# A change to a kernel

A Trainium2 kernel in raw Bass. Each change is traced through the code before it is run; then its result is given, and at the end why.

## The inputs

From the reference program:

~~~python
D_MODEL = 1024
BATCH = 1
SEQ = 512
DEPTH = 1
GRID_W = 64
CTX_LEN = 256
NA_HEADS = 8
NA_HEAD_DIM = 64
NA_WIDTH = NA_HEADS * NA_HEAD_DIM
NA_KH = 8
NA_KW = 16
NA_QB_W = 16
NA_KB_W = NA_QB_W + NA_KW
NA_NCB = GRID_W // NA_QB_W
HG_HEADS = 4
HG_DK = 128
HG_WIDTH = HG_HEADS * HG_DK
HG_CHUNK = 64
MIX_WIDTH = NA_WIDTH + HG_WIDTH
IN_COLS = 3 * NA_WIDTH + 5 * HG_WIDTH
PEER_HEADS = 8
PEER_NKEYS = 128
PEER_EXPERTS = PEER_NKEYS * PEER_NKEYS
PEER_TOPK = 16
PEER_DQ = 256
PEER_BLOCK = 128
N_MOD = 6
EPS = 1e-6
SB_HEADS = 8
SB_HEAD_DIM = 64
SB_WIDTH = SB_HEADS * SB_HEAD_DIM
MLA_HEADS = 8
MLA_NOPE_DIM = 64
MLA_ROPE_DIM = 32
MLA_V_DIM = 64
MLA_Q_RANK = 384
MLA_KV_RANK = 256
MLA_WIDTH = MLA_HEADS * MLA_V_DIM
MLA_QK_DIM = MLA_NOPE_DIM + MLA_ROPE_DIM
Q_BLOCK = 128
ROPE_BASE = 10000.0
SPLITS = (SB_WIDTH, SB_WIDTH, SB_WIDTH, SB_WIDTH,
          MLA_Q_RANK, MLA_KV_RANK, MLA_ROPE_DIM, MLA_WIDTH,
          D_MODEL, D_MODEL)
IN_WIDTH = int(sum(SPLITS))
def setup_inputs(seed=0):
    out = dict(first_inputs(seed))
    for name, value in second_inputs(seed + 1).items():
        if name != "x":
            out[name + "_2"] = value
    return out
def setup_inputs(seed=0):
    import zlib
    import numpy as np
    out = dict(_drawn_inputs(seed))
    spreads = {}
    factors = {'ctx': 2.833,
     'b_mod': 5.407,
     'norm1': 5.118,
     'norm2': 3.796,
     'na_rpb': 8.0,
     'hg_lb': 5.201,
     'hg_norm': 6.613,
     'b_ada_2': 8.0,
     'norm_gain_2': 8.0,
     'q_norm_gain_2': 8.0,
     'w_uq_2': 6.682,
     'kv_norm_gain_2': 8.0,
     'w_ukv_2': 3.224,
     'w_branch_b_2': 3.332,
     'final_norm_gain_2': 2.773}
    for name, (base, spread) in spreads.items():
        noise = np.random.default_rng([zlib.crc32(name.encode()), seed]).standard_normal(out[name].shape)
        drawn = base * np.exp(spread * noise) if base else spread * noise
        out[name] = jnp.asarray(drawn.astype(out[name].dtype))
    for name, factor in factors.items():
        out[name] = (out[name] * factor).astype(out[name].dtype)
    return out
~~~

## The kernel

This version passes the check below. Parts that the changes do not touch are left out, as marked.

~~~python
from contextlib import ExitStack
import numpy as np
import concourse.bass as bass
from concourse import mybir
F32 = mybir.dt.float32
F32R = mybir.dt.float32r
U32 = mybir.dt.uint32
I32 = mybir.dt.int32
ALU = mybir.AluOpType
ACT = mybir.ActivationFunctionType
AX = mybir.AxisListType
P = 128
D = 1024
T = 512
C = 256
KT = D // P
NH, DH = 8, 64
# ... lines 18 to 49 left out
        self.act, self.dve, self.after_act, self.after_dve, self.before = act, dve, after_act, after_dve, before
# ... lines 51 to 79 left out
    k.at = {name: i for i, (name, _) in enumerate(s)}
# ... lines 81 to 97 left out
def modulation(k, pe, name, rhs, at, width, tiles=range(4)):
# ... lines 99 to 107 left out
def phase_project(k):
    nc, ps = k.nc, k.ps
    with ExitStack() as ctx:
# ... lines 111 to 198 left out
        def _(pool):
# ... lines 200 to 202 left out
            pool.affine_select(out=k.ident[:], in_=k.zeros[:, 0:P], compare_op=ALU.not_equal, fill=1.0, base=0,
                               pattern=[[-1, P]], channel_multiplier=1).then_inc(consts, 1)
        @block.vector
        def _(dve):
# ... lines 207 to 210 left out
            dve.tensor_tensor(lbt[:, 0, :], lb0, lbt[:, 2, :], ALU.subtract).then_inc(lbs, 1)
            dve.tensor_tensor(lbt[:, 1, :], lb1, lbt[:, 2, :], ALU.subtract).then_inc(lbs, 1)
# ... lines 213 to 235 left out
            b16 = col(k, "b_mod", 0, 16).unsqueeze(2).to_broadcast([P, 16, 2])
            link(dve.tensor_tensor(m1[:], ps[:, 7, 0:32].rearrange("p (j s) -> p j s", s=2), b16, ALU.add))
            g8 = col(k, "norm1").unsqueeze(2).to_broadcast([P, 8, 2])
# ... lines 239 to 315 left out
def phase_neighbourhood(k):
# ... lines 317 to 319 left out
    N = len(items)
    variant = [0, 1, 1, 2]
    with ExitStack() as ctx:
        def sb(name, shape, dt=F32):
            return ctx.enter_context(nc.sbuf_tensor(name, shape, dt))
        toep = sb("toep", [P, ROWS, NH, KB + QB])
        bias = sb("bias", [P, 3, ROWS, NH, KB])
# ... lines 327 to 345 left out
        def _(pool):
            pool.wait_ge(loaded, 16 * (ROWS + 1))
            for v, off in enumerate((16, 8, 0)):
                pool.tensor_tensor(bias[:, v].rearrange("p a h m -> p (a h) m"),
                                   toep[:, :, :, off:off + KB].rearrange("p a h m -> p (a h) m"),
                                   mask[:, v, :].unsqueeze(1).to_broadcast([P, ROWS * NH, KB]),
# ... lines 352 to 444 left out
def phase_hgrn(k):
# ... lines 446 to 448 left out
    with ExitStack() as ctx:
# ... lines 450 to 481 left out
        def totals(pre, s, d):
# ... lines 483 to 485 left out
            return [x[:, :, at:at + 1].to_broadcast([P, HG * T // (2 * m), m]) for x in (a, b)]
# ... lines 487 to 529 left out
        def _(dve):
# ... lines 531 to 548 left out
            for d in range(2):
# ... lines 550 to 552 left out
                for s in range(10):
# ... lines 554 to 564 left out
                    if s <= LEV:
                        for half in range(2):
# ... lines 567 to 569 left out
                            if s == 0:
                                if d and half == 0:
                                    dve.wait_ge(av, HG)
                                ins = dve.tensor_tensor(dst, src, k.ident[:].unsqueeze(1).to_broadcast([P, 8, P]),
                                                        ALU.mult)
                            else:
                                dve.wait_ge(level_cp, n_mm(d, s - 1, half))
                                ins = dve.copy_predicated(
                                    dst, pred[:, d, s - 1, :].unsqueeze(1).to_broadcast([P, 8, P]), src)
# ... lines 579 to 730 left out
    def wait(self, eng, tiles=None):
        eng.wait_ge(self.done, self.t0 + (self.tiles if tiles is None else tiles))
def phase_route(k):
# ... lines 734 to 739 left out
    with ExitStack() as ctx:
# ... lines 741 to 785 left out
        def _(pool):
# ... lines 787 to 790 left out
            for u in range(UNITS):
# ... lines 792 to 796 left out
                for i in range(2):
                    pool.wait_ge(eqs, 2 * u + i + 1)
                    p4 = pick[:, u % 2, i].rearrange("p (h c) a -> p h c a", h=UP)
                    pool.tensor_tensor(p4, p4, indf[:, i::2, :].unsqueeze(2).to_broadcast([P, UP, TOPK, TOPK]),
                                       ALU.mult).then_inc(picked, 1)
        @block.vector
        def _(dve):
# ... lines 804 to 818 left out
            for u in range(UNITS):
# ... lines 820 to 839 left out
                link(dve.tensor_tensor(c4, val[:, 0::2, :].unsqueeze(3).to_broadcast([P, UP, TOPK, TOPK]),
                                       val[:, 1::2, :].unsqueeze(2).to_broadcast([P, UP, TOPK, TOPK]), ALU.add))
# ... lines 842 to 859 left out
                for i in range(2):
                    dve.tensor_tensor(pick[:, u % 2, i], half[:, i, :].unsqueeze(2).to_broadcast([P, UP * TOPK, TOPK]),
                                      io16[:].unsqueeze(1).to_broadcast([P, UP * TOPK, TOPK]),
# ... lines 863 to 866 left out
            dve.tensor_tensor(g, top[:], top[:, :, :, 0:1].to_broadcast([P, TT, PH, TOPK]), ALU.subtract)\
# ... lines 868 to 872 left out
            dve.tensor_tensor(g, g, small[:, 1].unsqueeze(3).to_broadcast([P, TT, PH, TOPK]), ALU.mult)\
# ... lines 874 to 903 left out
        def _(pe):
# ... lines 905 to 940 left out
            for i in range(6):
                modulation(k, pe, f"ada{i}", col(k, "c_2").unsqueeze(2), 96 + 4 * i, 1)
# ... lines 943 to 950 left out
def phase_spread(k):
# ... lines 952 to 956 left out
    with ExitStack() as ctx:
# ... lines 958 to 975 left out
        def _(dve):
            def body(o, half, i, n):
                for q in range(G // B):
                    dve.wait_ge(mixed, n * Q + (q + 1) * (B // 4))
                    for one, which in ((one2, 1), (one1, 0)):
                        last = dve.tensor_tensor(one[:, q * B:(q + 1) * B, :],
                                                 k.iota[:].unsqueeze(1).to_broadcast([P, B, P]),
                                                 k.selT[:, which, bass.ds(n * G + q * B, B)].unsqueeze(2)
                                                 .to_broadcast([P, B, P]), ALU.is_equal)
# ... lines 985 to 988 left out
        def _(pool):
            def body(o, half, i, n):
                for q in range(G // B):
                    pool.wait_ge(equal, n * (G // B) + (q + 1))
                    pool.tensor_tensor(one1[:, q * B:(q + 1) * B, :], one1[:, q * B:(q + 1) * B, :],
                                       k.selT[:, 2, bass.ds(n * G + q * B, B)].unsqueeze(2)
                                       .to_broadcast([P, B, P]), ALU.mult).then_inc(built, 1)
# ... lines 996 to 1021 left out
        def _(sp):
# ... lines 1023 to 1028 left out
            with sp.Fori(0, T // (2 * TB)) as o:
                for half in range(2):
                    sp.wait_ge(evac, o * (2 * Q * NI) + (Q * NI * (half + 1) + Q))
                    sp.dma_start(k.gates[:, bass.ds(o * 2 + half, 1)], gs[half][:].unsqueeze(1))\
# ... lines 1033 to 1037 left out
def split_low(eng, low, x, high):
    return eng.tensor_tensor(low, x, high.bitcast(F32), ALU.subtract)
# ... lines 1040 to 1044 left out
def phase_experts(k):
    nc, ps = k.nc, k.ps
    GE = EXPERT_TILES
    NG = NKEYS // GE
    with ExitStack() as ctx:
# ... lines 1050 to 1052 left out
        u_high, u_low = [sb(f"u_{x}", [P, 2, KT * GE * P], F32R) for x in ("high", "low")]
        v_high, v_low = [sb(f"v_{x}", [P, 2, GE, D], F32R) for x in ("high", "low")]
# ... lines 1055 to 1057 left out
        w_high, w_low = [sb(f"w_{x}", [P, 2, GE, T], F32R) for x in ("high", "low")]
        h_high, h_low = [sb(f"h_{x}", [P, KT, T], F32R) for x in ("high", "low")]
# ... lines 1060 to 1095 left out
        def _(pe):
# ... lines 1097 to 1106 left out
            def down(i, b, first=False):
                pe.wait_ge(v_split, i * 2 + (b + 1))
                pe.wait_ge(w_split, i * 2 + (b + 1))
                for n in range(KT):
                    if not (first and n < 4):
                        pe.wait_ge(added, i * (2 * KT) + (KT * b + n - 3))
                    for j in range(GE):
                        at = slice(n * P, (n + 1) * P)
                        last = matmul_split(pe, ps[:, 4 + n % 4, :], (v_high[:, b, j, at], v_low[:, b, j, at]),
                                            (w_high[:, b, j, :], w_low[:, b, j, :]), j == 0, j == GE - 1)
# ... lines 1117 to 1129 left out
        def _(act):
# ... lines 1131 to 1146 left out
            def high_w(i, b):
# ... lines 1148 to 1150 left out
                split_high(act, w_high[:, b], w[:, b]).then_inc(w_hi, 1)
# ... lines 1152 to 1196 left out
        def _(dve):
# ... lines 1198 to 1209 left out
            def low_w(i, b):
                dve.wait_ge(w_hi, i * 2 + (b + 1))
                split_low(dve, w_low[:, b], w[:, b], w_high[:, b]).then_inc(w_split, 1)
# ... lines 1213 to 1240 left out
NOPE, ROPE, VD = 64, 32, 64
QKD = NOPE + ROPE
PIECE = 1024
RAWS = 3
SPLITS = 2
def second_tiles():
    tiles, pieces = [], []
    def piece(name, i, kinds):
# ... lines 1249 to 1251 left out
    for i in range(3):
        piece("cq", i, [("cq", i)])
    for i in range(2):
        piece("ckv", i, [("ckv", i)])
    piece("rot", 0, [("rot", 0)])
    piece("swp", 0, [("swp", 0)])
    for name in ("sq", "sk", "sv"):
        for i in range(4):
            piece(name, i, [(name, i)])
    projected = len(tiles)
    for h in range(NH):
        piece("uq", h, [("uqm", h), ("uqs", h)])
    for i in range(2):
        piece("kn", i, [("kn", 4 * i + j) for j in range(4)])
    piece("kv", 0, [("kv", t) for t in range(4)])
    for i in range(4):
        piece("sz", i, [("sz", i)])
    for i in range(8):
        piece("ga", i, [("ga", i)])
    for i in range(4):
        piece("bra", i, [("bra", 2 * i), ("bra", 2 * i + 1)])
    attended = len(tiles)
    for i in range(4):
        piece("mz", i, [("mz", i)])
    for i in range(8):
        piece("gb", i, [("gb", i)])
    for i in range(4):
        piece("brb", i, [("brb", 2 * i), ("brb", 2 * i + 1)])
    for i in range(8):
        piece("wo", i, [("wo", i)])
    return tiles, pieces, projected, attended
TILES2, PIECES2, PROJECTED, ATTENDED = second_tiles()
BY_ACT = {"cq", "ckv", "sq", "sk", "uqm", "kn", "kv", "sz", "ga", "mz", "gb"}
BY_DVE = {"rot", "swp", "uqm", "uqs", "sz", "bra", "mz", "brb", "wo"}
FIRST2 = [j for j in range(len(TILES2)) if j == 0 or TILES2[j][2] != TILES2[j - 1][2]]
def last_tile(piece):
    return max(j for j, t in enumerate(TILES2) if t[2] == piece)
def tile_no(kind, n):
    return next(j for j, t in enumerate(TILES2) if t[0:2] == (kind, n))
def read_by(kinds, upto):
    return sum(t[0] in kinds or (t[0] == "sv" and t[1] == 3 and kinds is BY_ACT) for t in TILES2[:upto])
def piece_of(f, name, i):
# ... lines 1294 to 1303 left out
    def swapped(w):
        return np.concatenate([w[:, ROPE // 2:], w[:, :ROPE // 2]], axis=1)
    at = {"cq": 2048, "ckv": 2432, "sq": 0, "sk": 512, "sz": 1536, "mz": 2720, "ga": 3232, "gb": 4256}
# ... lines 1307 to 1313 left out
    elif name == "uq":
        w = f["w_uq_2"][0][:, i * QKD:(i + 1) * QKD]
        got = np.concatenate([among(w, 0), among(swapped(w[:, NOPE:]), NOPE)], axis=1)
    elif name in ("kn", "kv"):
        w = f["w_ukv_2"][0].reshape(-1, NH, NOPE + VD)
        if name == "kn":
            got = np.concatenate([among(w[:, 4 * i + j, :NOPE], 0) for j in range(4)], axis=1)
        else:
            got = blocks(w[:, :, NOPE:].reshape(-1, NH * VD))
# ... lines 1323 to 1331 left out
    pe.matmul(out, wh, ml, start=False, stop=False)
    return pe.matmul(out, wl, mh, start=False, stop=stop)
def second_block(k):
    nc, ps = k.nc, k.ps
    R = slice(NOPE, QKD)
    TT = T // P
    items = [(kind, h, i) for kind in ("stick", "soft") for h in range(NH) for i in range(TT)]
    N = len(items)
    TB = (6, 7)
    with ExitStack() as ctx:
        def sb(name, shape, dt=F32):
            return ctx.enter_context(nc.sbuf_tensor(name, shape, dt))
        raw = sb("w2_raw", [P, RAWS, PIECE])
        whi, wlo = sb("w2_high", [P, SPLITS, PIECE], F32R), sb("w2_low", [P, SPLITS, PIECE], F32R)
        hhi, hlo = sb("h2_high", [P, KT, T], F32R), sb("h2_low", [P, KT, T], F32R)
        Q = sb("sqkv", [P, 12, T])
        M = sb("mqkv", [P, 20, T])
        ghi, glo = sb("g2_high", [P, 5, T], F32R), sb("g2_low", [P, 5, T], F32R)
        w = sb("at_w", [P, 3, T])
        rest = sb("at_rest", [P, 2, T])
        prod = sb("at_prod", [P, T])
        pT = sb("at_wT", [P, 2, T])
        nmax, sums = sb("at_nmax", [P, N]), sb("at_sums", [P, N, 2])
        cmask = sb("causal_mask", [P, 2, P])
        so, mo = sb("stick_out", [P, 4, T]), sb("soft_out", [P, 4, T])
        sig = sb("gate_tmp", [P, T])
        sinT, cosT = sb("sinT", [P, T]), sb("cosT", [P, T])
        a3, rope_cols = sb("f_gain", [P, 8]), sb("rope_cols", [P, 2])
        sq, sk, sv = Q[:, 0:4], Q[:, 4:8], Q[:, 8:12]
        merged = Q[:, 0:8]
        mq, mk, mv = M[:, 0:8], M[:, 8:16], M[:, 16:20]
        full, squares, rt = M[:, 0:8], M[:, 8:16], M[:, 16]
        cq, ckv, rtq, rtkv = M[:, 0:3], M[:, 3:5], M[:, 6], M[:, 7]
        gsq = [M[:, 16 + t] if t < 4 else M[:, 5] for t in range(5)]
        gate_b = M[:, 0:8]
        k_pe, rope_x, rope_s = so[:, 0], mo[:, 0], mo[:, 1]
        pos_i, turns = mo[:, 2].bitcast(I32), mo[:, 3]
        raw_in = k.sem("w2_loaded", RAWS)
        w_high, w_low = k.sem("w2_highs"), k.sem("w2_lows")
        tile_mm, act_read, dve_read = k.sem("t2_mm"), k.sem("t2_act_read"), k.sem("t2_dve_read")
        rope_in, angles, sines, f_chain = k.sem("rope_loaded"), k.sem("rope_angles"), k.sem("rope_sines"), k.sem("f_dve_chain")
        n_sq, n_sum, n_eps, n_root, n_y, t_high, t_low = (k.sem(f"n2_{x}") for x in (
            "squared", "summed", "mean", "rooted", "scaled", "highs", "lows"))
        kpe_done, mk_rot = k.sem("k_pe_ready"), k.sem("mk_rot_ready")
        made, scored, masked, acted = k.sem("causal_masks"), k.sem("at_scored"), k.sem("at_masked"), k.sem("at_acted")
        ready, turned, turned_sb, summed, stored = (k.sem("at_ready"), k.sem("at_turned"), k.sem("at_turned_sb"),
                                                    k.sem("at_summed"), k.sem("at_stored"))
        chain_at, gated, m_done = k.sem("at_dve_chain"), k.sem("gate_done"), k.sem("merged_ready")
        o_done, out_stored = k.sem("out_done"), k.sem("out_stored")
        G0, O0 = KT, KT + 5
        GATE0, MERGED0 = KT + 5, KT + 13
        block = ctx.enter_context(nc.Block())
        def weights(j, block0, n, rows=P):
            p = TILES2[j][2] % SPLITS
            return [(whi[:, p, (block0 + t) * P:(block0 + t) * P + rows], wlo[:, p, (block0 + t) * P:(block0 + t) * P + rows])
                    for t in range(n)]
        def width(n):
            return (items[n][2] + 1) * P
        early, late = list(range(PROJECTED, tile_no("sz", 0))), list(range(tile_no("sz", 0), ATTENDED))
        fill = {n: [] for n in range(N + 4)}
        for x, j in enumerate(early):
            fill[1 + x * 31 // len(early)].append(j)
        for x, j in enumerate(late):
            fill[N // 2 + 4 + x * (N // 2 - 4) // len(late)].append(j)
        @block.sync
        def _(sp):
            sp.dma_start(pos_i[R], k.dram["positions"].to_broadcast([ROPE, T])).then_inc(rope_in, 16)
            sp.dma_start(rope_cols[R], k.dram["rope_cols"]).then_inc(rope_in, 16)
            for i in range(len(PIECES2)):
                if i >= RAWS:
                    sp.wait_ge(w_low, i - RAWS + 1)
                sp.dma_start(raw[:, i % RAWS, :], k.dram["w2"][i]).then_inc(raw_in[i % RAWS], 16)
            o = k.out.rearrange("(k p) t -> p k t", p=P)
            for n in range(0, KT, 2):
                sp.wait_ge(o_done, n + 2)
                sp.dma_start(o[:, n:n + 2, :], full[:, n:n + 2, :]).then_inc(out_stored, 16)
            sp.wait_ge(out_stored, 16 * (KT // 2))
        @block.gpsimd
        def _(pool):
            for j, base in enumerate((0, 1)):
                pool.affine_select(out=cmask[:, j, :], in_=k.zeros[:, 0:P], compare_op=ALU.is_gt, fill=NEG,
# ... lines 1413 to 1420 stand in the diff
                pe.wait_ge(n_sq, t + 1)
                last = pe.matmul(ps[:, 5, :], k.ones[:], squares[:, t, :], start=t == 0, stop=t == KT - 1)
            last.then_inc(n_sum, 1)
            def banks_free(j):
                before = [x for x in range(j) if TILES2[x][0] != "sv"]
                if len(before) >= 2:
                    x = before[-2] + 1
                    if n := read_by(BY_ACT, x):
                        pe.wait_ge(act_read, n)
                    if n := read_by(BY_DVE, x):
                        pe.wait_ge(dve_read, n)
                return TB[len(before) % 2]
            def tile(j):
                kind, n, piece = TILES2[j]
                if j in FIRST2:
                    pe.wait_ge(w_low, piece + 1)
                if kind == "sv":
                    for tt in range(TT):
                        for t in range(2):
                            cut = slice(t * 512, (t + 1) * 512)
                            kt, rows = 2 * n + t, slice(tt * P, (tt + 1) * P)
                            last = split3(pe, ps[:, tt, :], (hhi[:, kt, rows], hlo[:, kt, rows]),
                                          (whi[:, piece % SPLITS, cut], wlo[:, piece % SPLITS, cut]), kt == 0, kt == KT - 1)
                    last.then_inc(tile_mm, 1)
                    return
                bank = banks_free(j)
                out = ps[:, bank, :]
                if kind == "kv":
                    rows = slice(n * P, (n + 1) * P)
                    for t in range(2):
                        cut = slice(t * 512, (t + 1) * 512)
                        last = split3(pe, out, (ghi[:, 3 + t, rows], glo[:, 3 + t, rows]),
                                      (whi[:, piece % SPLITS, cut], wlo[:, piece % SPLITS, cut]), t == 0, t == 1)
                    last.then_inc(tile_mm, 1)
                    return
                if kind in ("uqm", "uqs"):
                    if j == PROJECTED:
                        pe.wait_ge(t_low, G0 + 5)
                    w3, src = weights(j, 3 * (kind == "uqs"), 3), [(ghi[:, t, :], glo[:, t, :]) for t in range(3)]
                elif kind == "kn":
                    w3, src = weights(j, 2 * (n % 4), 2), [(ghi[:, 3 + t, :], glo[:, 3 + t, :]) for t in range(2)]
                elif kind in ("bra", "brb"):
                    if n == 0:
                        pe.wait_ge(t_low, GATE0 + (4 if kind == "bra" else 8))
                    w3, src = weights(j, 4 * (n % 2), 4), [(ghi[:, t, :], glo[:, t, :]) for t in range(4)]
                elif kind == "wo":
                    w3, src = weights(j, 0, KT), [(hhi[:, t, :], hlo[:, t, :]) for t in range(KT)]
                else:
                    w3, src = weights(j, 0, KT), [(hhi[:, t, :], hlo[:, t, :]) for t in range(KT)]
                for t in range(len(w3)):
                    if j == 0:
                        pe.wait_ge(t_low, t + 1)
                    if j == tile_no("wo", 0):
                        pe.wait_ge(t_low, MERGED0 + t + 1)
                    last = split3(pe, out, w3[t], src[t], t == 0, t == len(w3) - 1)
                last.then_inc(tile_mm, 1)
            def scores(n):
                kind, h, i = items[n]
                if n >= 2:
                    pe.wait_ge(acted, n - 1)
                if n == 0:
                    pe.wait_ge(act_read, read_by(BY_ACT, PROJECTED))
                if n == N // 2:
                    pe.wait_ge(act_read, read_by(BY_ACT, tile_no("sz", 0)))
                    pe.wait_ge(dve_read, read_by(BY_DVE, tile_no("sz", 0)))
                    pe.wait_ge(mk_rot, 1)
                if kind == "stick":
                    a, hp = DH * (h % 2), h // 2
                    q, key = sq[a:a + DH, hp], sk[a:a + DH, hp]
                else:
                    q, key = mq[0:QKD, h], mk[0:QKD, h]
                pe.matmul(ps[:, n % 2, 0:width(n)], q[:, i * P:(i + 1) * P], key[:, 0:width(n)], start=True,
                          stop=True).then_inc(scored, 1)
            def turn(n):
                pe.wait_ge(ready, n + 1)
                if n >= 2:
                    pe.wait_ge(turned_sb, n - 1)
                for j in range(items[n][2] + 1):
                    last = pe.transpose(ps[:, 2 + n % 2, j * P:(j + 1) * P], w[:, n % 3, j * P:(j + 1) * P], k.ident[:])
                last.then_inc(turned, 1)
# ... lines 1501 to 1518 left out
            for n in range(N + 4):
# ... lines 1520 to 1525 left out
                for j in fill[n]:
                    tile(j)
            for j in range(ATTENDED, len(TILES2)):
                tile(j)
                kind, n, _ = TILES2[j]
# ... lines 1531 to 1538 left out
        def _(act):
            def high(i):
                act.wait_ge(raw_in[i % RAWS], 16 * (i // RAWS + 1))
                if i >= SPLITS:
                    act.wait_ge(tile_mm, last_tile(i - SPLITS) + 1)
                act.activation(whi[:, i % SPLITS, :], raw[:, i % RAWS, :], ACT.Copy).then_inc(w_high, 1)
            def evac(j):
                kind, n, piece = TILES2[j]
# ... lines 1547 to 1554 left out
                before = [x for x in range(j) if TILES2[x][0] != "sv"]
# ... lines 1556 to 1566 left out
                elif kind == "kn":
                    act.activation(mk[0:NOPE, n, :], bank[0:NOPE], ACT.Copy).then_inc(act_read, 1)
# ... lines 1569 to 1577 left out
                        act.wait_ge(gated, c)
                    act.activation(sig[:], bank, ACT.Sigmoid).then_inc(act_read, 1)
                    act.wait_ge(gated, c + 1)
                    act.activation(ghi[:, n, :], (mo if kind == "mz" else so)[:, n, :], ACT.Copy).then_inc(t_high, 1)
            def exps(n):
                kind, h, i = items[n]
                W = width(n)
                act.wait_ge(masked, n + 1)
                if n >= 3:
                    act.wait_ge(turned, n - 2)
                if kind == "stick":
                    if n >= 2:
                        act.wait_ge(ready, n - 1)
                    act.activation(w[:, n % 3, 0:W], ps[:, n % 2, 0:W], ACT.Sigmoid)
                    act.activation(rest[:, n % 2, 0:W], ps[:, n % 2, 0:W], ACT.Sigmoid, scale=-1.0).then_inc(acted, 1)
                else:
                    act.activation(w[:, n % 3, 0:W], ps[:, n % 2, 0:W], ACT.Exp, scale=QKD ** -0.5,
                                   bias=nmax[:, n:n + 1], accum_out=sums[:, n, 0:1]).then_inc(acted, 1)
            def turned_out(n):
                act.wait_ge(turned, n + 1)
                if n >= 2:
                    act.wait_ge(summed, n - 1)
                act.activation(pT[:, n % 2, 0:width(n)], ps[:, 2 + n % 2, 0:width(n)], ACT.Copy).then_inc(turned_sb, 1)
            for t in range(KT):
                act.activation(squares[:, t, :], k.xT[:, t, :], ACT.Square).then_inc(n_sq, 1)
            high(0)
            act.wait_ge(angles, 2)
            act.activation(sinT[R], sinT[R], ACT.Sin).then_inc(sines, 1)
            act.activation(cosT[R], cosT[R], ACT.Sin).then_inc(sines, 1)
            act.wait_ge(n_eps, 1)
            act.activation(rt, rt, ACT.Sqrt).then_inc(n_root, 1)
            for t in range(KT):
                act.wait_ge(n_y, t + 1)
                act.activation(hhi[:, t, :], full[:, t, :], ACT.Identity, bias=k.ada[:, t:t + 1]).then_inc(t_high, 1)
            for j in range(PROJECTED):
                kind, n, piece = TILES2[j]
                if j in FIRST2:
                    high(piece + 1)
                evac(j)
                if (kind, n) == ("ckv", 1):
                    act.wait_ge(act_read, read_by(BY_ACT, j + 1))
                    for t in range(5):
                        act.activation(gsq[t], M[:, t, :], ACT.Square).then_inc(n_sq, 1)
                if (kind, n) == ("sq", 2):
                    for x, root in enumerate((rtq, rtkv)):
                        act.wait_ge(n_eps, x + 2)
                        act.activation(root, root, ACT.Sqrt).then_inc(n_root, 1)
                if kind == "sk":
                    for t in ((0, 1), (2,), (3,), (4,))[n]:
                        act.wait_ge(n_y, G0 + t + 1)
                        act.activation(ghi[:, t, :], M[:, t, :], ACT.Copy).then_inc(t_high, 1)
            for n in range(N + 4):
                if n < N:
                    exps(n)
                for j in fill[n]:
                    if j in FIRST2:
                        high(TILES2[j][2] + 1)
                if 0 <= n - 2 < N:
                    turned_out(n - 2)
                for j in fill[n - 1] if n else []:
                    evac(j)
            for j in fill[N + 3]:
                evac(j)
            for j in range(ATTENDED, len(TILES2)):
                kind, n, piece = TILES2[j]
                if j in FIRST2 and piece + 1 < len(PIECES2):
                    high(piece + 1)
                evac(j)
                if kind == "brb":
                    act.wait_ge(m_done, n + 1)
                    act.activation(hhi[:, n, :], merged[:, n, :], ACT.Copy).then_inc(t_high, 1)
                if kind == "wo":
                    act.wait_ge(dve_read, read_by(BY_DVE, j + 1))
                    act.activation(squares[:, n, :], k.xT[:, n, :], ACT.Square).then_inc(n_sq, 1)
            act.wait_ge(n_eps, 4)
            act.activation(rt, rt, ACT.Sqrt).then_inc(n_root, 1)
            for t in range(KT):
                act.wait_ge(n_y, O0 + t + 1)
                act.activation(full[:, t, :], full[:, t, :], ACT.Copy,
                               scale=col(k, "final_norm_gain_2", t, t + 1)).then_inc(o_done, 1)
# ... lines 1658 to 1667 stand in the diff
                    return
                before = [x for x in range(j) if TILES2[x][0] != "sv"]
                bank = ps[:, TB[len(before) % 2], :]
                dve.wait_ge(tile_mm, j + 1)
                if kind in ("rot", "uqm"):
                    dve.tensor_tensor(rope_x[R], bank[R], cosT[R], ALU.mult).then_inc(dve_read, 1)
                    dve.wait_ge(dve_read, read_by(BY_DVE, j + 1))
                elif kind in ("swp", "uqs"):
                    dve.tensor_tensor(rope_s[R], bank[R], sinT[R], ALU.mult).then_inc(dve_read, 1)
                    dve.wait_ge(dve_read, read_by(BY_DVE, j + 1))
                    if kind == "swp":
                        dve.tensor_tensor(k_pe[R], rope_x[R], rope_s[R], ALU.add).then_inc(kpe_done, 1)
                    else:
                        link(dve.tensor_tensor(mq[R, n, :], rope_x[R], rope_s[R], ALU.add))
                elif kind in ("sz", "mz"):
                    o = (mo if kind == "mz" else so)[:, n, :]
                    c = n + 4 * (kind == "mz")
                    dve.wait_ge(act_read, read_by(BY_ACT, j + 1))
                    dve.tensor_tensor(sig[:], bank, sig[:], ALU.mult).then_inc(dve_read, 1)
                    dve.wait_ge(dve_read, read_by(BY_DVE, j + 1))
                    dve.tensor_tensor(o, o, sig[:], ALU.mult).then_inc(gated, 1)
                    dve.wait_ge(t_high, GATE0 + c + 1)
                    dve.tensor_tensor(glo[:, n, :], o, ghi[:, n, :].bitcast(F32), ALU.subtract).then_inc(t_low, 1)
                elif kind == "bra":
                    dve.wait_ge(act_read, read_by(BY_ACT, tile_no("ga", n) + 1))
                    dve.tensor_tensor(merged[:, n, :], bank, merged[:, n, :], ALU.mult).then_inc(dve_read, 1)
                elif kind == "brb":
                    dve.wait_ge(act_read, read_by(BY_ACT, tile_no("gb", n) + 1))
                    dve.tensor_tensor(gate_b[:, n, :], bank, gate_b[:, n, :], ALU.mult).then_inc(dve_read, 1)
                    dve.wait_ge(dve_read, read_by(BY_DVE, j + 1))
                    dve.tensor_tensor(merged[:, n, :], merged[:, n, :], gate_b[:, n, :], ALU.add).then_inc(m_done, 1)
                    dve.wait_ge(t_high, MERGED0 + n + 1)
                    dve.tensor_tensor(hlo[:, n, :], merged[:, n, :], hhi[:, n, :].bitcast(F32), ALU.subtract)\
                       .then_inc(t_low, 1)
                else:
                    dve.scalar_tensor_tensor(k.xT[:, n, :], bank, k.ada[:, 16 + n:17 + n], k.xT[:, n, :], ALU.mult,
                                             ALU.add).then_inc(dve_read, 1)
            def rope_angles():
                a, b, c = turns[R], sinT[R], cosT[R]
                dve.wait_ge(rope_in, 32)
                link(dve.tensor_copy(b, pos_i[R]))
                link(dve.tensor_scalar(b, b, rope_cols[R, 0:1], None, ALU.mult))
                link(dve.tensor_scalar(a, b, 1.0 / (2 * np.pi), None, ALU.mult))
                link(dve.tensor_scalar(a, a, 12582912.0, 12582912.0, ALU.add, ALU.subtract))
                for part in TWO_PI:
                    link(dve.scalar_tensor_tensor(b, a, -part, b, ALU.mult, ALU.add))
                link(dve.tensor_scalar(c, b, np.pi / 2, None, ALU.add))
                link(dve.tensor_scalar(a, c, PI_DOWN, -2 * np.pi, ALU.is_gt, ALU.mult))
                link(dve.tensor_tensor(c, c, a, ALU.add))
                dve.tensor_scalar(b, b, PI_DOWN, -PI_DOWN, ALU.min, ALU.max).then_inc(angles, 1)
                dve.tensor_scalar(c, c, PI_DOWN, -PI_DOWN, ALU.min, ALU.max).then_inc(angles, 1)
                dve.wait_ge(sines, 2)
                link(dve.tensor_scalar(b, b, rope_cols[R, 1:2], None, ALU.mult))
            def mask(n):
                kind, h, i = items[n]
                W = width(n)
                dve.wait_ge(scored, n + 1)
                diag = ps[:, n % 2, W - P:W]
                if kind == "stick":
                    dve.tensor_tensor(diag, diag, cmask[:, 0, :], ALU.add).then_inc(masked, 1)
                else:
                    link(dve.tensor_tensor(diag, diag, cmask[:, 1, :], ALU.add))
                    link(dve.tensor_reduce(nmax[:, n:n + 1], ps[:, n % 2, 0:W], AX.X, ALU.max, negate=True))
                    dve.tensor_scalar(nmax[:, n:n + 1], nmax[:, n:n + 1], QKD ** -0.5, None, ALU.mult).then_inc(masked, 1)
            def finish(n):
                kind, h, i = items[n]
                W = width(n)
                dve.wait_ge(acted, n + 1)
                if kind == "stick":
                    if n:
                        dve.wait_ge(ready, n)
                    down = prod[:, T - 2::-1] if W == T else prod[:, T - 2:T - 1 - W:-1]
                    link(dve.tensor_tensor_scan(out=down, data0=rest[:, n % 2, W - 1:0:-1], data1=k.zeros[:, 0:W - 1],
                                                initial=1.0, op0=ALU.mult, op1=ALU.add))
                    dve.tensor_tensor(w[:, n % 3, 0:W], w[:, n % 3, 0:W], prod[:, T - W:T], ALU.mult).then_inc(ready, 1)
                else:
                    link(dve.reciprocal(sums[:, n, 1:2], sums[:, n, 0:1]))
                    dve.tensor_scalar(w[:, n % 3, 0:W], w[:, n % 3, 0:W], sums[:, n, 1:2], None, ALU.mult).then_inc(ready, 1)
            def store(pair):
                dve.wait_ge(summed, 8 * pair + 8)
                if pair == 0:
                    dve.wait_ge(mk_rot, 1)
                o = (so if pair < 4 else mo)[:, pair % 4, :]
# ... lines 1751 to 1757 stand in the diff
            link(dve.reciprocal(rt, rt))
            for t in range(KT):
                dve.scalar_tensor_tensor(full[:, t, :], k.xT[:, t, :], a3[:, t:t + 1], rt, ALU.mult, ALU.mult).then_inc(n_y, 1)
                if t:
                    dve.wait_ge(t_high, t)
                    dve.scalar_tensor_tensor(hlo[:, t - 1, :], full[:, t - 1, :], k.ada[:, t - 1:t],
                                             hhi[:, t - 1, :].bitcast(F32), ALU.add, ALU.subtract).then_inc(t_low, 1)
            dve.wait_ge(t_high, KT)
            dve.scalar_tensor_tensor(hlo[:, KT - 1, :], full[:, KT - 1, :], k.ada[:, KT - 1:KT],
# ... lines 1767 to 1774 stand in the diff
                    for x, (root, bank, size) in enumerate(((rtq, 4, 3 * P), (rtkv, 5, 2 * P))):
                        dve.tensor_scalar(root, ps[:, bank, :], 1.0 / size, EPS, ALU.mult, ALU.add).then_inc(n_eps, 1)
                if (kind, n) == ("sq", 3):
                    dve.wait_ge(n_root, 3)
                    link(dve.reciprocal(rtq, rtq))
                    link(dve.reciprocal(rtkv, rtkv))
                if kind == "sk":
                    for t in ((0, 1), (2,), (3,), (4,))[n]:
                        gain = col(k, "q_norm_gain_2", t, t + 1) if t < 3 else col(k, "kv_norm_gain_2", t - 3, t - 2)
                        dve.scalar_tensor_tensor(M[:, t, :], M[:, t, :], gain, rtq if t < 3 else rtkv, ALU.mult,
                                                 ALU.mult).then_inc(n_y, 1)
                if kind == "sv" and n < 3:
                    for t in ((0, 1), (2, 3), (4,))[n]:
                        dve.wait_ge(t_high, G0 + t + 1)
                        dve.tensor_tensor(glo[:, t, :], M[:, t, :], ghi[:, t, :].bitcast(F32), ALU.subtract).then_inc(t_low, 1)
            dve.wait_ge(made, 3)
            for n in range(N + 4):
                if n < N:
# ... lines 1793 to 1801 stand in the diff
                    evac(j)
            for j in fill[N + 3]:
# ... lines 1804 to 1811 stand in the diff
            dve.wait_ge(n_root, 4)
            link(dve.reciprocal(rt, rt))
            for t in range(KT):
                dve.tensor_tensor(full[:, t, :], k.xT[:, t, :], rt, ALU.mult).then_inc(n_y, 1)
def build(nc, dram, out):
    with ExitStack() as ctx:
        k = Kernel(nc=nc, dram=dram, out=out)
        def sem(name, n=None):
            if n is None:
                return ctx.enter_context(nc.semaphore(name))
            return [ctx.enter_context(nc.semaphore(f"{name}{i}")) for i in range(n)]
        def sb(name, shape, dt=F32, where=ctx):
            return where.enter_context(nc.sbuf_tensor(name, shape, dt))
        k.sem = sem
        k.norm_sems = [sem(f"norm_{x}") for x in ("squared", "summed", "mean", "rooted", "inverse", "scaled", "done")]
        k.norms, k.norm_tiles = 0, 0
        k.ps = ctx.enter_context(nc.psum_tensor("ps", [P, 8, 512], F32))
        k.xT = sb("xT", [P, KT, T])
        k.cols = sb("cols", [P, NCOL])
        k.ones = sb("ones", [P, P])
        k.zeros = sb("zeros", [P, T])
        k.ident = sb("ident", [P, P])
        k.mod = sb("mod", [P, 48])
        k.sc = sb("silu_c", [P, KT, 2])
        k.ada = sb("ada", [P, 24])
        k.ring_full = sem("ring_full", SLOTS)
        first = ctx.enter_context(ExitStack())
        k.mixT = sb("mixT", [P, KT, T], where=first)
        k.ring = sb("ring", [P, SLOTS, KT * CHUNK], where=first)
        plan_stream(k)
        with ExitStack() as hg:
            k.hq = sb("hq", [P, HG, T], where=hg)
            k.fx = [sb(f"fx{d}", [P, HG, T], where=hg) for d in range(2)]
            k.fc = [sb(f"fc{d}", [P, HG, C], where=hg) for d in range(2)]
            k.hgate = sb("hgate", [P, HG, T], where=hg)
            k.ix = sb("ix", [P, 4, 512], where=hg)
            k.ic = sb("ic", [P, 2, 512], where=hg)
            with ExitStack() as na:
                k.qT = sb("qT", [P, 4, T], where=na)
                k.kT = sb("kT", [P, 4, T + C], where=na)
                k.vw = sb("vw", [P, 8, 512], where=na)
                k.vc = sb("vc", [P, 2, 512], where=na)
                phase_project(k)
                phase_neighbourhood(k)
            phase_hgrn(k)
        k.gates = nc.dram_tensor("gates", [NKEYS, T // TOKEN_BLOCK, NKEYS, TOKEN_BLOCK], F32, kind="Internal").ap()
        with ExitStack() as peer:
            k.selT = sb("selT", [P, 3, T], where=peer)
            k.io_int = sb("io_int", [P, P], I32, where=peer)
            k.iota = sb("iota", [P, P], where=peer)
            phase_route(k)
            phase_spread(k)
        phase_experts(k)
        first.close()
        second_block(k)
def lay_out(inputs):
    f = {n: np.asarray(a) for n, a in inputs.items()}
    def columns(v):
        return np.ascontiguousarray(v.reshape(-1, P).T)
    a = {"xT": f["x"][0].T, "ctxT": f["ctx"][0].T}
    a["cols"] = np.concatenate([columns(f[name]) for name, _ in _COLS], axis=1)
    for name in ("w_mod", "w_in", "w_out", "peer_wq"):
        a[name] = f[name][0]
    padded = np.pad(f["na_rpb"][0].transpose(1, 0, 2), ((0, 0), (0, 0), (QB, QB)))
    a["rpb_shifted"] = np.stack([padded[:, :, QB - 1 - q:QB - 1 - q + KB + QB] for q in range(QB)])
    q, key = np.arange(P)[:, None] % QB, np.arange(KB)[None, :]
    a["win_mask"] = np.stack([np.where((key >= first) & (key < first + KB // 2), 0.0, NEG).astype(np.float32)
                              for first in (np.maximum(q - 8, 0), q, np.minimum(q + 8, 16))], axis=1)
    t, s = np.arange(P)[None, :], np.arange(P)[:, None]
    pred = np.stack([(t >> lv) == (s >> lv) + 1 for lv in range(7)]) \
        & np.stack([(t >> lv + 1) == (s >> lv + 1) for lv in range(7)])
    a["pred"] = np.stack([pred, pred.transpose(0, 2, 1)]).transpose(2, 0, 1, 3).astype(np.float32)
    a["keysT"] = f["peer_keys"][0].transpose(3, 0, 1, 2).reshape(P, 2 * PH, NKEYS)
    group = EXPERT_TILES * P
    a["uT"] = f["peer_u"][0].reshape(-1, group, KT, P).transpose(0, 3, 2, 1).reshape(-1, P, KT * group)
    a["peer_v"] = f["peer_v"][0]
    a["w_ada_2"] = f["w_ada_2"][0]
    a["w2"] = np.stack([piece_of(f, name, i) for name, i in PIECES2])
    a["positions"] = f["positions_2"]
    i = np.arange(ROPE)
    a["rope_cols"] = np.stack([10000.0 ** (-(2 * (i % (ROPE // 2))) / ROPE), np.where(i < ROPE // 2, -1.0, 1.0)],
# ... lines 1893 to 1905 left out
~~~

## The check

Each version is built for the chip and then run in the instruction-level simulator with its race detector on. The run must end, and the outputs must be finite and agree with the reference within bounds. A version can fail by a data race, a semaphore race, a deadlock, NaN or inf, wrong values, a read of memory that it has not written, or a refusal by the build. The simulator fills memory that was never written with NaN and refuses most reads of bytes that still belong to an earlier tile.

## Change 1, to the kernel above

~~~diff
--- before.py
+++ after.py
@@ -1413,8 +1413,17 @@
                                    base=base, pattern=[[-1, P]], channel_multiplier=1).then_inc(made, 1)
             pool.memset(prod[:, T - 1:T], 1.0).then_inc(made, 1)
             pool.wait_ge(made, 3)
-            pool.wait_ge(kpe_done, 1)
-            pool.tensor_copy(mk[R], k_pe[R].unsqueeze(1).to_broadcast([ROPE, NH, T])).then_inc(mk_rot, 1)
+            def low(i):
+                pool.wait_ge(w_high, i + 1)
+                pool.tensor_tensor(wlo[:, i % SPLITS, :], raw[:, i % RAWS, :], whi[:, i % SPLITS, :].bitcast(F32),
+                                   ALU.subtract).then_inc(w_low, 1)
+            for i in range(len(PIECES2)):
+                low(i)
+                if PIECES2[i][0] == "uq" and PIECES2[i][1] == 0:
+                    pool.wait_ge(w_low, i + 1)
+                    pool.wait_ge(kpe_done, 1)
+                    pool.tensor_copy(mk[R], k_pe[R].unsqueeze(1).to_broadcast([ROPE, NH, T])).then_inc(mk_rot, 1)
+                    pool.wait_ge(mk_rot, 1)
         @block.tensor
         def _(pe):
             for t in range(KT):
@@ -1658,10 +1667,6 @@
         @block.vector
         def _(dve):
             link = chain(dve, chain_at)
-            def low(i):
-                dve.wait_ge(w_high, i + 1)
-                dve.tensor_tensor(wlo[:, i % SPLITS, :], raw[:, i % RAWS, :], whi[:, i % SPLITS, :].bitcast(F32),
-                                  ALU.subtract).then_inc(w_low, 1)
             def evac(j):
                 kind, n, piece = TILES2[j]
                 if kind not in BY_DVE:
@@ -1751,7 +1756,6 @@
                 dve.tensor_copy(o, ps[:, 4 + pair % 2, :]).then_inc(stored, 1)
             dve.scalar_tensor_tensor(a3[:], k.ada[:, 8:16], 1.0, col(k, "norm_gain_2"), ALU.add, ALU.mult)
             rope_angles()
-            low(0)
             dve.wait_ge(n_sum, 1)
             dve.tensor_scalar(rt, ps[:, 5, :], 1.0 / D, EPS, ALU.mult, ALU.add).then_inc(n_eps, 1)
             dve.wait_ge(n_root, 1)
@@ -1767,8 +1771,6 @@
                                      hhi[:, KT - 1, :].bitcast(F32), ALU.add, ALU.subtract).then_inc(t_low, 1)
             for j in range(PROJECTED):
                 kind, n, piece = TILES2[j]
-                if j in FIRST2:
-                    low(piece + 1)
                 evac(j)
                 if (kind, n) == ("sq", 1):
                     dve.wait_ge(n_sum, 2)
@@ -1793,9 +1795,6 @@
                     mask(n)
                 if 0 <= n - 1 < N:
                     finish(n - 1)
-                for j in fill[n]:
-                    if j in FIRST2:
-                        low(TILES2[j][2] + 1)
                 if n >= 11 and n % 8 == 3:
                     store(n // 8 - 1)
                 for j in fill[n - 1] if n else []:
@@ -1804,8 +1803,6 @@
                 evac(j)
             for j in range(ATTENDED, len(TILES2)):
                 kind, n, piece = TILES2[j]
-                if j in FIRST2 and piece + 1 < len(PIECES2):
-                    low(piece + 1)
                 evac(j)
             dve.wait_ge(n_sum, 3)
             dve.tensor_scalar(rt, ps[:, 5, :], 1.0 / D, EPS, ALU.mult, ALU.add).then_inc(n_eps, 1)
~~~

### Trace

1. The hunks in order.
 - Pool: the direct `kpe_done` wait and `mk[R]` copy become a loop over all `PIECES2`. It runs `low(i)` (reads `raw`, `whi`; writes `wlo`; waits `w_high`; increments `w_low`). After the piece `("uq", 0)` comes the `mk[R]` copy with waits on `w_low`, `kpe_done` and `mk_rot`.
 - Vector: the definition of `low` goes.
 - Vector: `low(0)` after `rope_angles()` goes.
 - Vector: `low(piece + 1)` goes from the `PROJECTED` loop.
 - Vector: `low` goes from the attention loop.
 - Vector: `low` goes from the tail loop.

2. Count of lows. ACT issues `high(0)` and then `high(piece + 1)` for each first tile of a piece, in the projected loop, in `fill[n]` and in the tail under `piece + 1 < len(PIECES2)`. That is each index once, ascending. Pool runs `low(0..len-1)` in the same order, so `w_low` reaches len. The last piece, `wo` 7, has its high issued at `wo` 6. The counts match.

3. Slots of `wlo`, 2 deep. Could Pool, now running eagerly, overwrite a half that PE still reads? For i=0 and 1 nothing was there. For i=2, `high(2)` waits `tile_mm >= last_tile(0)+1` before `w_high` becomes 3, and `low(2)` waits `w_high >= 3`. A middle trip, i=19 (`uq` 0), needs the tiles of piece 17 finished. The last trip has the same form. The wait in ACT covers both `whi` and `wlo`.

4. Slots of `whi` and `raw`. ACT overwrites `whi` half i%2 after `tile_mm` of piece i-2, and PE began that piece only after `w_low >= (i-2)+1`, so Pool's read of it is over. SP reloads `raw` slot i%3 after `w_low >= i-2`, which means `low(i-3)` is complete; `low(i-3)` followed `w_high`, hence ACT's read too. Pool's read of fresh `raw` bytes follows ACT's `raw_in` wait through `w_high`. Ordered throughout.

5. Is `w_low` still sound as a count? Only Pool increments it, and each increment sits on the producing instruction. The Trainium skill's GPSIMD page warns that consecutive Pool instructions are no barrier between the Q7 cores. Here `low(i)` and `low(i+1)` use different halves, and neither reads the other's output. Each operand keeps to its own partitions. The readers, PE and SP, wait on the semaphore.

6. Legality. `tensor_tensor` with subtract on SBUF operands; no PSUM is involved. `raw` and `whi.bitcast(F32)` are fp32, and `wlo` is F32R, of the same size and shape [128, 1024]. No rule cited by the Trainium skill forbids that dtype on GpSimd; it does not say how the engine rounds F32R. Finite fp32 differences remain either way.

7. Could the `kpe_done` wait close a cycle? Pieces are `cq` 0–2, `ckv` 3–4, `rot` 5, `swp` 6, then `sq/sk/sv` 7–18, and `uq` 0 is 19. Pool stops after `low(19)`. `kpe_done` comes from the vector evacuation of `swp`, which needs tile 6 and thus `w_low >= 7`, already given. Before that evacuation the vector queue waits on norm, angle and `t_high` events of the opening only, none from a low beyond 18. `high(19)` itself is issued at `sv` 3. `store(0)` at n=11 waits `mk_rot`, which needs only that. No cycle.

8. The copy to `mk[R]`. It now happens later. `k_pe` is `so[:, 0]`, first overwritten by `store(0)`, which waits `mk_rot >= 1`. `mk` is `M[:, 8:16]`, earlier `squares`; PE's sum of these precedes tile 0, hence `kpe_done`. ACT's `kn` writes rows 0:64, Pool rows 64:96. Scores at N//2 = 32 wait `mk_rot`. Closed.

9. What rode on the removed lows? PE's `w_low` waits used to imply vector progress. PE's reads of vector results: `hlo` waits `t_low` per t at tile 0; `glo` waits `t_low >= G0+5` at `PROJECTED`; `bra`/`brb` wait `GATE0+4` and `GATE0+8`; `wo` waits `MERGED0+t+1`; banks 6 and 7 wait `dve_read`. These are explicit.

10. One is not: `mq[R, n]` is added after the `dve_read` increment of `uqs`. Could soft scores read it early? There are 28 early tiles (16 `uq`, 8 `kn`, 4 `kv`); `uqs` 7 is x=15, in fill 1+15*31//28 = 17, evacuated on the vector at n=18. `scores(32)` waits `acted >= 31`; ACT's `exps(30)` waited `masked >= 31`, and `mask(30)` stands after n=18 in the vector queue, with links completing the add before. This chain does not pass through `w_low`, so it survives.

11. The vector's `w_high` waits also ordered it after ACT. Its writes to `M[:, 6]`, `M[:, 7]` at `sq` 1 (`rtq`, `rtkv`) overwrite `full`, which ACT read for `hhi`; the vector waited `t_high >= KT`. `mq[R]` over `cq`/`ckv` follows the `t_high >= G0+5` waits at `sv` and `n_sum >= 2`. `sig`, `merged` and `gate_b` each wait `act_read`. `hlo[:, n]` at `brb` follows `tile_mm` of a tile that PE issues after `gb`.

12. ACT against vector through PE. ACT's `gsq[0]` is `M[:, 16]`, the old `rt`; ACT waited `n_y` through KT, after the vector's uses of `rt`. ACT's `cq` writes over `full` follow tile 0, which waited all eight `t_low`. ACT's `uqm` writes on `M[:, 6:8]` follow `t_low >= G0+5`. `mv` over `M[:, 16:20]` follows PE's own sums. Lines 1501–1518, with PE's `values` sums, are left out; `stored` and `summed` are among their semaphores, untouched by the diff.

13. Vector neighbours left by the removals. After `rope_angles()` the next instruction waits `n_sum`, and its write to `rt` has no earlier reader. `a3`, written before `rope_angles`, is followed by links. No removed line gave a same-engine completion wait, since `low` waited only on ACT.

14. Weighing. The riskiest new access is Pool's write of `wlo[:, i % SPLITS]` against PE's reads of piece i-2; ACT's `act.wait_ge(tile_mm, last_tile(i - SPLITS) + 1)` before `w_high` closes it. The second risk, ordering lost with the vector as source of `w_low`, closes at each place traced. What is left is a build refusal over an F32R output on Pool, which nothing cited supports. The forecast is a pass.

Verdict before the run: it passes the check (chance of passing: 87 in 100).

### Result

The version passed the check. It also gave the right result on a Trainium2 chip.

## Why change 1 passed

A near version failed with a data race:

~~~text
RaceCondition: Serialization hazard (Pool instruction with Q7 core 4 reading SBUF partitions 64-79 then Pool instruction with Q7 core 0 reading SBUF partitions 64-79): the earlier instruction is Pool instruction #318 and engine Pool is only synchronized with Pool instructions through #316 when the current instruction issues; two Q7 cores both reading, or both writing, the same 16 SBUF partitions at the same time can corrupt data and hang the Pool engine (seen on trn2 hardware). Make the Pool engine wait for the earlier instruction's completion before it issues the current one.
Earlier instruction:
[cut]
~~~

From that version to this one:

~~~diff
--- before.py
+++ after.py
@@ -1413,4 +1413,5 @@
                                    base=base, pattern=[[-1, P]], channel_multiplier=1).then_inc(made, 1)
             pool.memset(prod[:, T - 1:T], 1.0).then_inc(made, 1)
+            pool.wait_ge(made, 3)
             def low(i):
                 pool.wait_ge(w_high, i + 1)
@@ -1420,7 +1421,8 @@
                 low(i)
                 if PIECES2[i][0] == "uq" and PIECES2[i][1] == 0:
-                    pool.wait_ge(made, 3)
+                    pool.wait_ge(w_low, i + 1)
                     pool.wait_ge(kpe_done, 1)
                     pool.tensor_copy(mk[R], k_pe[R].unsqueeze(1).to_broadcast([ROPE, NH, T])).then_inc(mk_rot, 1)
+                    pool.wait_ge(mk_rot, 1)
         @block.tensor
         def _(pe):
~~~

The easiest place to break was the `mk[R]` copy, now set between the lows on the same Pool queue. Pool cores are counted from an operand's start partition. `low(i)` starts at partition 0, so core 4 reads 64-79. The copy reads `k_pe[R]` from partition 64, so there core 0 reads 64-79.

The rule comes from the message: two Pool cores must not both read, or both write, the same 16 partitions at the same time, and Pool must wait for the earlier completion. The GPSIMD page adds that consecutive Pool instructions are not a barrier between cores.

`pool.wait_ge(w_low, i + 1)` makes the `uq` 0 low complete before the copy. `pool.wait_ge(mk_rot, 1)` makes the copy complete before the next low. The near version had neither; its `pool.wait_ge(made, 3)` covers only the opening Pool instructions. Its message, core 4 then core 0, fits a low followed by the copy; #318 is likely the low of `uq` 0, though the message does not name it. The reverse order, copy then next low, is not run.

In the kernel before the change no low ran on Pool, so `pool.wait_ge(made, 3)` just before the copy was enough. Lows among themselves share one core map.

The trace in hindsight. The forecast was right, but the trace missed the main risk. Step 5 cited the Pool warning and tested only `low(i)` against `low(i+1)`, not the copy from partition 64. Step 8 checked the copy's bytes against other engines and never its core map.

Step 14 is false in "The riskiest new access is Pool's write of `wlo[:, i % SPLITS]`": the riskiest is the copy beside the lows, closed by the `w_low, i + 1` and `mk_rot` waits. Its "What is left is a build refusal" is false for the same reason, since that hazard had not been examined. Step 13 is false in "No removed line gave a same-engine completion wait": from i=2 on, `low(i)` waited `w_high`, `high(i)` had waited `tile_mm`, and PE had waited `w_low` of an earlier low on the vector engine, so such an order did exist through ACT and PE; the run shows that nothing left needed it. Step 7's "of the opening only" leaves out the `tile_mm` and `dve_read` waits of the `rot` evacuation, which need no low beyond 5, so its conclusion stands. The recounted numbers hold: piece 19 for `uq` 0, 28 early tiles, fill 17, evacuation at 18.

The result settles step 6's doubt about an F32R output on Pool. Step 10 leans on the left-out `chain`, and step 12 on left-out lines of ACT's `evac` and PE's sums.

To carry over. When work moves onto the Pool queue, compare the start partitions of neighbouring Pool operands.
